# A change to a kernel

A Trainium2 kernel in raw Bass. Each change is traced through the code before it is run; then its result is given, and at the end why.

## The inputs

From the reference program:

~~~python
D_MODEL = 1024
BATCH = 1
SEQ = 1024
DEPTH = 2
DEC_BATCH = 1
DEC_SEQ = 64
PAST_LEN = 256
CHUNK = 64
Q_BLOCK = 128
N_EVEN = (DEPTH + 1) // 2
N_ODD = DEPTH // 2
HEAD_DIM = 64
H_A = 4
DK_A = HEAD_DIM
DV_A = 2 * HEAD_DIM
H_B = 8
DK_B = HEAD_DIM
H_C = D_MODEL // HEAD_DIM
C_PAST_CHUNKS = 8
C_BAND_PAST = C_PAST_CHUNKS * CHUNK
REL_CLIP = 256
D_FF = 4 * D_MODEL
NORM_EPS = 1e-6
A_QK = H_A * 2 * DK_A
A_V = H_A * DV_A
B_QK = H_B * DK_B
D_IN_EVEN = 2 * A_QK + A_V + 3 * B_QK + H_B
D_MIX = A_V + B_QK
NEG_INF = -1e30
kernel_name = 'hybrid_streaming_encoder_step'
_drawn_inputs = setup_inputs
def setup_inputs(seed: int = 0) -> dict:
    key = jax.random.key(seed)
    ks = jax.random.split(key, 32)
    def nrm(k, shape, scale=1.0):
        return scale * jax.random.normal(k, shape, jnp.float32)
    w_c = min(C_BAND_PAST, PAST_LEN)
    return {
        'x_prompt': nrm(ks[0], (BATCH, SEQ, D_MODEL)),
        'x_sample': nrm(ks[1], (DEC_BATCH, DEC_SEQ, D_MODEL)),
        'cache_a_k': nrm(ks[2], (N_EVEN, DEC_BATCH, PAST_LEN, H_A, 2 * DK_A)),
        'cache_a_v': nrm(ks[3], (N_EVEN, DEC_BATCH, PAST_LEN, H_A, DV_A)),
        'cache_b_k': nrm(ks[4], (N_EVEN, DEC_BATCH, PAST_LEN, H_B, DK_B)),
        'cache_b_v': nrm(ks[5], (N_EVEN, DEC_BATCH, PAST_LEN, H_B, DK_B)),
        'cache_b_logf': jax.nn.log_sigmoid(2.0 + nrm(ks[6], (N_EVEN, DEC_BATCH, PAST_LEN, H_B), 0.5)),
        'cache_c_k': nrm(ks[7], (N_ODD, DEC_BATCH, w_c, H_C, HEAD_DIM)),
        'cache_c_v': nrm(ks[8], (N_ODD, DEC_BATCH, w_c, H_C, HEAD_DIM)),
        'w_in_even': nrm(ks[9], (N_EVEN, D_MODEL, D_IN_EVEN), D_MODEL ** -0.5),
        'b_forget': 2.0 + nrm(ks[10], (N_EVEN, H_B), 0.1),
        'lam_q1': nrm(ks[11], (N_EVEN, DK_A), 0.1),
        'lam_k1': nrm(ks[12], (N_EVEN, DK_A), 0.1),
        'lam_q2': nrm(ks[13], (N_EVEN, DK_A), 0.1),
        'lam_k2': nrm(ks[14], (N_EVEN, DK_A), 0.1),
        'subln_g': 1.0 + nrm(ks[15], (N_EVEN, DV_A), 0.05),
        'w_out_even': nrm(ks[16], (N_EVEN, D_MIX, D_MODEL), D_MIX ** -0.5),
        'w_in_odd': nrm(ks[17], (N_ODD, D_MODEL, 3 * D_MODEL), D_MODEL ** -0.5),
        'rel_bias': nrm(ks[18], (N_ODD, H_C, 2 * REL_CLIP + 1), 0.5),
        'w_out_odd': nrm(ks[19], (N_ODD, D_MODEL, D_MODEL), D_MODEL ** -0.5),
        'g_pre_mix': 1.0 + nrm(ks[20], (DEPTH, D_MODEL), 0.05),
        'g_post_mix': 1.0 + nrm(ks[21], (DEPTH, D_MODEL), 0.05),
        'g_pre_ffn': 1.0 + nrm(ks[22], (DEPTH, D_MODEL), 0.05),
        'g_post_ffn': 1.0 + nrm(ks[23], (DEPTH, D_MODEL), 0.05),
        'w_ffn_up': nrm(ks[24], (DEPTH, D_MODEL, D_FF), D_MODEL ** -0.5),
        'w_ffn_down': nrm(ks[25], (DEPTH, D_FF, D_MODEL), D_FF ** -0.5),
    }
def setup_inputs(seed=0):
    import zlib
    import numpy as np
    out = dict(_drawn_inputs(seed))
    spreads = {}
    factors = {}
    for name, (base, spread) in spreads.items():
        noise = np.random.default_rng([zlib.crc32(name.encode()), seed]).standard_normal(out[name].shape)
        drawn = base * np.exp(spread * noise) if base else spread * noise
        out[name] = __import__('jax').numpy.asarray(drawn.astype(out[name].dtype))
    for name, factor in factors.items():
        out[name] = (out[name] * factor).astype(out[name].dtype)
    return out
~~~

## The kernel

This version passes the check below. Parts that the changes do not touch are left out, as marked.

~~~python
import concourse.bass as bass
from concourse import mybir
from contextlib import ExitStack, contextmanager
P = 128
D_MODEL, D_FF = 1024, 4096
KT_D = D_MODEL // P
N_PROMPT, N_SAMPLE, N_CACHE = 1024, 64, 256
TOK = N_PROMPT + N_SAMPLE
CHUNKS = [(0, 384), (384, 384), (768, 320)]
GROUPS = 8
FF_GROUPS = 8
KCOLS = N_PROMPT + N_CACHE + N_SAMPLE
# ... lines 13 to 15 left out
ORDER = [7, 6, 5, 4, 3, 2, 1, SAMPLE, 0]
S_AT = [24, 18, 12, 8, 4, 0, 0, 0, 0]
NEG = -1e30
EPS = 1e-6
LAM_INIT = 0.2
N_MM = 3 * KT_D
# ... lines 22 to 28 left out
def key_tiles(kind, b):
    _, k0, n, _ = block_of(kind, b)
# ... lines 31 to 34 left out
        self.what, self.block, self.m, self.tiles, self.engine = what, block, m, tiles, engine
# ... lines 36 to 58 left out
        u.bank = n % 2
        u.prev = flat[n - 2] if n >= 2 else None
    return slots, flat, count
USES = {k: bank_uses(k) for k in "ABC"}
class Section:
    def __init__(self, kind, layer, reps, per, units=0, att="", g0=0, proj=False, f=0, last=False, nxt=0):
        self.kind, self.layer, self.reps, self.per = kind, layer, reps, per
        self.units = units
        self.att, self.g0, self.proj = att, g0, proj
        self.f, self.last, self.nxt = f, last, nxt
        self.base, self.unit, self.loaded = {}, 0, 0
    def at(self, i, name, k=0):
        v = self.base.get(name, 0) + k
        return v if self.reps == 1 else i * self.per.get(name, 0) + v
# ... lines 73 to 76 left out
STAGE = [0, 1, 2, 0]
def stage_loads(units):
    return {f"ld{s}": 16 * sum(STAGE[u] == s for u in units) for s in range(3)}
def add(*counts):
# ... lines 81 to 86 left out
def make_sections():
    out = []
    triple, quad = stage_loads(range(3)), stage_loads(range(4))
    def attention(layer, kind, g0, reps, proj):
        _, flat, count = USES[kind]
# ... lines 92 to 97 left out
        if proj:
            per = add(per, dict(D=9, evA=9, whi=3, wlo=3, kc=16, ost=16), triple)
        else:
            per = add(per, dict(whi=1, wlo=1, ld0=16, os0=64, os1=48, ohi=8, olo=8))
        out.append(Section("ATT", layer, reps, per, units=3 * proj, att=kind, g0=g0, proj=proj))
    for layer in (0, 1):
        n = 4 if layer == 0 else 3
        out.append(Section("T0", layer, 1, add(dict(D=3 * n, evA=3 * n, whi=3, wlo=3, kc=16), triple), units=n))
# ... lines 106 to 112 left out
        out.append(Section("OUT", layer, 1, add(dict(D=24, evA=24, whi=8, wlo=8), quad, quad), units=8))
        for f, reps in ((0, 1), (1, FF_GROUPS - 2), (FF_GROUPS - 1, 1)):
            last = f == FF_GROUPS - 1
            nxt = 4 if not last else 3 if layer == 0 else 0
            per = add(dict(D=36, evA=12, evD=24, uhi=12, um=12, uu=12, whi=4 + nxt, wlo=4 + nxt), quad, stage_loads(range(nxt)))
            out.append(Section("FF", layer, reps, per, units=8, f=f, last=last, nxt=nxt))
    base, unit, loaded = add(dict(whi=4, wlo=4), quad, {name: 1 for name in FROM_ONE}), 0, 4
    for s in out:
# ... lines 121 to 123 left out
        base = add(base, {name: v * s.reps for name, v in s.per.items()})
    assert base["wlo"] == unit == loaded
    return out, base, unit
SECTIONS, TOTALS, UNITS = make_sections()
def section(kind, layer, last=False):
    return next(s for s in SECTIONS if s.kind == kind and s.layer == layer and (not last or s.last))
# ... lines 130 to 149 stand in the diff
        return t % 12 // 4, t % 4 == 0 and t < 12
    return t // KT_D, t % KT_D == 0
NORM_ON = 9
def build_program(nc, x_in, w_in, gains_in, subg_in, bf_in, lam_in, kcache, vcache, logf_cache, alibi, rel_bias,
                  ident_in, identb_in, tri_in, y_out, k_out, v_out, logf_out, vband_out):
# ... lines 155 to 157 left out
    with ctx:
# ... lines 159 to 167 left out
        XH, XL = own("XH", [P, 8 * TOK], f32r), own("XL", [P, 8 * TOK], f32r)
# ... lines 169 to 176 left out
        ST, RS = own("ST", [P, 3]), own("RS", [P, 3])
# ... lines 178 to 181 left out
        XRES, _ = place("XRES", r, [P, 8 * TOK])
        U, _ = place("U", r, [P, 8 * TOK], f32r)
        ACC, z = place("ACC", r + xb, [P, 8 * TOK])
# ... lines 185 to 188 left out
        TS, _ = place("TS", z2, [P, 2, 384])
# ... lines 190 to 220 left out
        ps = ctx.enter_context(nc.psum_tensor("ps", [P, 8, 512], f32))
        def semaphore(name):
            return ctx.enter_context(nc.semaphore("s_" + name))
        names = ("D evA evD "
                 "ld0 ld1 ld2 whi wlo "
                 "qkhi qklo kc vc kst vst bias cm "
                 "S ttr nm ex ri cs comb "
                 "xpe xA xD "
                 "ms rs on2 "
                 "ost os0 os1 ohi olo "
                 "uhi um uu").split()
# ... lines 232 to 238 stand in the diff
            if not isinstance(value, int) or value > 0:
                eng.wait_ge(sem[name], value)
        @contextmanager
        def runs(eng, sec):
            if sec.reps == 1:
                yield None
            else:
                with eng.Fori(0, sec.reps, 1) as i:
                    yield i
        def ct(buf, c, k, n=1):
            o, w = CHUNKS[c]
            return buf[:, 8 * o + k * w:8 * o + (k + n) * w]
        def gain(which, k):
            j = KT_D * GAINS.index(which) + k
# ... lines 253 to 259 stand in the diff
            wait(eng, "fst", 48)
        def transposed(use, bank):
            rows = [P if use.what == "V" and t != SAMPLE + 2 else N_SAMPLE if use.what == "V" else t[1] for t in use.tiles]
            first = use.tiles[0] if use.what == "V" else use.tiles[0][0] // P
            buf = V[:, :, :] if use.what == "V" else PT[:, use.m, :, :]
            full = sum(n == P for n in rows)
            out = []
            if full:
                out.append((buf[:, first:first + full, :].rearrange("p t q -> p (t q)"), bank[:, 0:full * P]))
            if full < len(rows):
                last = use.tiles[-1] if use.what == "V" else first + full
                out.append((buf[0:N_SAMPLE, last, :], bank[0:N_SAMPLE, full * P:(full + 1) * P]))
            return out
        @block.sync
        def _(sp):
            def load_unit(sec, i, k, u, prev):
                n = sec.pick(i, sec.loaded + k, sec.per["wlo"])
                wait(sp, "wlo", sec.pick(i, sec.loaded + k - prev + 1, sec.per["wlo"]))
# ... lines 278 to 293 left out
            for sec in SECTIONS:
                if sec.kind == "T0":
                    wait(sp, "uu", sec.at(None, "uu"))
# ... lines 297 to 309 left out
                elif sec.kind == "ATT":
# ... lines 311 to 313 left out
                    with runs(sp, sec) as i:
                        g = sec.pick(i, sec.g0, 1)
                        wait(sp, "ttr", sec.at(i, "ttr"))
# ... lines 317 to 325 left out
                        wait(sp, "xpe", sec.at(i, "xpe"))
                        sp.dma_start(V[:, 8:10, :], vcache[g, :, :, :]).then_inc(sem["vc"], 16)
                        wait(sp, "evA", sec.at(i, "evA"))
# ... lines 329 to 368 left out
        def _(pool):
            def lo_unit(sec, i, k, u):
                pool.wait_ge(sem["whi"], sec.pick(i, sec.loaded + k + 1, sec.per["wlo"]))
                pool.tensor_tensor(WL[u][:, :], WS[STAGE[u]][:, :], WH[u][:, :].bitcast(f32), ALU.subtract)\
                    .then_inc(sem["wlo"], 1)
            def norm(n, c, what):
                o, w = CHUNKS[c]
                cols = slice(8 * o, 8 * (o + w))
                if what == "post_load" and n in (2, 4):
                    pool.wait_ge(sem["D"], section("FF", n // 2 - 1, True).at(None, "D", 12 + 8 * (c + 1)))
                    pool.wait_ge(sem[f"xst{c}"], 16 * (n - 1))
                    pool.dma_start(ct(XRES, c, 0, 8), x_scr[n - 2][:, cols]).then_inc(sem[f"xl{c}"], 16)
                elif what in ("post_pow", "pre_pow"):
                    j = JOBS.index((n, c, what[:-4]))
                    pool.wait_ge(sem["st"], j + 1)
                    full = w // P
                    ins = pool.tensor_tensor(RS[:, 0:full], ST[:, 0:full], halfpow[:, 0:full], ALU.pow)
                    if w % P:
                        h = w % P
                        ins = pool.tensor_tensor(RS[0:h, full:full + 1], ST[0:h, full:full + 1], halfpow[0:h, 0:1], ALU.pow)
# ... lines 389 to 410 stand in the diff
            def sum_square(n, t):
                c, first = square_of(n, t)
                o, w = CHUNKS[c]
                pool.wait_ge(sem["sqo"], SQUARES * (n - 1) + t + 1)
                if first:
                    pool.tensor_copy(PSO[:, o:o + w], SQ[:, t % 2, 0:w]).then_inc(sem["sum"], 1)
                else:
                    pool.wait_ge(sem["sum"], SQUARES * (n - 1) + t)
                    pool.tensor_tensor(PSO[:, o:o + w], PSO[:, o:o + w], SQ[:, t % 2, 0:w], ALU.add).then_inc(sem["sum"], 1)
            first = Section("START", 0, 1, dict(wlo=4))
            for c, (o, w) in enumerate(CHUNKS):
                pool.dma_start(ct(XRES, c, 0, 8), x_in[:, 8 * o:8 * (o + w)]).then_inc(sem[f"xl{c}"], 16)
# ... lines 423 to 427 left out
            for c in range(3):
                norm(0, c, "pre_pow")
                norm(0, c, "pre_lo")
                if c == 1:
                    lo_unit(first, None, 3, 3)
            for sec in SECTIONS:
                if sec.kind == "T0":
                    for s in range(9):
                        if s >= 6:
                            lo_unit(sec, None, s - 6, s - 6)
                        if sec.layer == 1:
                            norm_at(2, NORM_ON + s)
                elif sec.kind == "ATT":
# ... lines 441 to 444 left out
                    with runs(pool, sec) as i:
# ... lines 446 to 457 left out
                        if not sec.proj:
                            lo_unit(sec, i, 0, 3)
                            for o in range(8):
                                pool.wait_ge(sem["ohi"], sec.at(i, "ohi", o + 1))
                                src = (QT, VT)[o % 2] if o < 7 else OT
                                for c, (t0, w) in enumerate(CHUNKS):
                                    ins = pool.tensor_tensor(ct(XL, c, o), src[:, t0:t0 + w], ct(XH, c, o).bitcast(f32), ALU.subtract)
                                ins.then_inc(sem["olo"], 1)
                elif sec.kind == "OUT":
                    n = 1 + 2 * sec.layer
                    pool.wait_ge(sem["D"], sec.at(None, "D", 1))
                    for c, (t0, w) in enumerate(CHUNKS):
                        if n == 3:
                            pool.wait_ge(sem[f"xst{c}"], 32)
                        src = x_in if n == 1 else x_scr[1]
# ... lines 473 to 481 stand in the diff
                            if t >= 8:
                                lo_unit(sec, i, t - 8, t - 8)
                            if sec.f == 0:
                                norm_at(1 + 2 * sec.layer, NORM_ON + t)
                        for t in range(12):
# ... lines 487 to 496 stand in the diff
        @block.scalar
        def _(act):
            def hi_unit(sec, i, k, u, uses, release):
                st = STAGE[u]
                act.wait_ge(sem[f"ld{st}"], sec.at(i, f"ld{st}", 16 * uses))
                wait(act, "D", release)
                act.copy(WH[u][:, :], WS[st][:, :]).then_inc(sem["whi"], 1)
            def norm(n, c, what):
                w = CHUNKS[c][1]
                if what == "pre_sq":
# ... lines 507 to 518 stand in the diff
            def square(n, t, src):
                wait(act, "sum", SQUARES * (n - 1) + t - 1)
                return act.activation(SQ[:, t % 2, 0:CHUNKS[square_of(n, t)[0]][1]], src, ACT.Square)
            def empty_qkv(s, bank):
                c, u = s // 3, s % 3
                t0, w = CHUNKS[c]
                if u == 0:
                    act.activation(QT[:, t0:t0 + w], bank[:, 0:w], ACT.Copy, scale=0.125).then_inc(sem["evA"], 1)
                elif u == 1 and c < 2:
                    act.copy(KT[:, t0:t0 + w], bank[:, 0:w]).then_inc(sem["evA"], 1)
                elif u == 1:
                    act.copy(KT[:, t0:N_PROMPT], bank[:, 0:N_PROMPT - t0])
                    act.copy(KT[:, N_PROMPT + N_CACHE:], bank[:, N_PROMPT - t0:w]).then_inc(sem["evA"], 1)
                else:
                    act.copy(VT[:, t0:t0 + w], bank[:, 0:w]).then_inc(sem["evA"], 1)
# ... lines 534 to 537 left out
            for c in range(3):
                norm(0, c, "pre_sq")
            norm(0, 0, "pre_hi")
            hi_unit(first, None, 3, 3, 2, 0)
            act.wait_ge(sem["rbias"], 16)
            act.copy(RB1[:, 383:767], RB0[:, 129:513][:, ::-1]).then_inc(sem["rel"], 1)
            act.copy(RB1[:, 767:768], RB0[:, 128:129]).then_inc(sem["rel"], 1)
            act.copy(RB1[:, 0:383], RB0[:, 512:513].to_broadcast([16, 383])).then_inc(sem["rel"], 1)
            act.wait_ge(sem["const"], 96)
            act.wait_ge(sem["rels"], 16)
            for sec in SECTIONS:
                if sec.kind == "T0":
# ... lines 550 to 558 left out
                    if sec.layer == 0:
                        for c, (t0, w) in enumerate(CHUNKS):
                            act.wait_ge(sem["D"], 10 + c)
                            act.activation(ZF[:, t0:t0 + w], ps[0:8, (9 + c) % 2, 0:w], ACT.Identity, bias=bF[:, 0:1])\
                                .then_inc(sem["evA"], 1)
# ... lines 564 to 569 left out
                elif sec.kind == "ATT":
# ... lines 571 to 574 left out
                    with runs(act, sec) as i:
                        def empty(use):
                            act.wait_ge(sem["xpe"], sec.at(i, "xpe", use.n + 1))
                            bank = ps[:, 6 + use.bank, :]
                            if use.what == "OT":
                                q0 = block_of(kind, use.block)[0]
                                w = N_SAMPLE if use.block == SAMPLE else P
                                if kind == "A":
                                    act.activation(OT[:, q0:q0 + w], bank[:, 0:w], ACT.Copy, scale=subg[:, 0:1]).then_inc(sem["xA"], 1)
                                else:
                                    act.copy(OT[:, q0:q0 + w], bank[:, 0:w]).then_inc(sem["xA"], 1)
                                return
                            for dst, src in transposed(use, bank):
                                ins = act.copy(dst, src)
                            ins.then_inc(sem["xA"], 1)
# ... lines 590 to 606 left out
                        def output_hi(o):
# ... lines 608 to 613 left out
                            for c, (t0, w) in enumerate(CHUNKS):
                                ins = act.copy(ct(XH, c, o), src[:, t0:t0 + w])
                            ins.then_inc(sem["ohi"], 1)
                        wait(act, "S", sec.at(i, "S"))
                        act.wait_ge(sem["evA"], sec.at(i, "evA"))
                        act.copy(Qh[:, 0:TOK], QT[:, :]).then_inc(sem["qkhi"], 1)
                        act.wait_ge(sem["kc"], sec.at(i, "kc"))
                        act.copy(Kh[:, :], KT[:, :]).then_inc(sem["qkhi"], 1)
# ... lines 622 to 649 left out
                elif sec.kind == "OUT":
                    for t in range(24):
# ... lines 652 to 654 left out
                        square(1 + 2 * sec.layer, t, ps[:, t % 6, 0:w]).then_inc(sem["sqo"], 1)
                        act.copy(ct(ACC, c, 4 * q + u), ps[:, t % 6, 0:w]).then_inc(sem["evA"], 1)
# ... lines 657 to 660 left out
                else:
                    with runs(act, sec) as i:
                        for t in range(12):
# ... lines 664 to 668 left out
                            act.activation(TU[:, t % 2, 0:w], ps[:, t % 6, 0:w], ACT.Relu).then_inc(sem["evA"], 1)
                            act.wait_ge(sem["evA"], sec.at(i, "evA", t + 1))
                            if sec.f == 0:
                                act.wait_ge(sem[f"xst{c}"], 16 * (1 + 2 * sec.layer))
                            act.activation(ct(U, c, u), TU[:, t % 2, 0:w], ACT.Square).then_inc(sem["uhi"], 1)
                            if c == 2:
                                hi_unit(sec, i, u, u, 2 if u == 3 else 1, sec.at(i, "D", t + 1))
                            if sec.f == 0:
                                norm_at(1 + 2 * sec.layer, NORM_ON + t)
                        for t in range(12):
                            c, u = t // 4, t % 4
                            for v in (2 * t, 2 * t + 1) if sec.last else ():
                                act.wait_ge(sem["evD"], sec.at(i, "evD", v + 1))
                                square(2 + 2 * sec.layer, v, ct(ACC, c, v % 8)).then_inc(sem["sqo"], 1)
# ... lines 683 to 685 left out
                            if sec.last:
                                norm_at(2 + 2 * sec.layer, t - 3)
                    if sec.last and sec.layer == 1:
                        for tick in range(NORM_ON, LAST_TICK + 1):
                            norm_at(4, tick)
        @block.vector
        def _(dve):
            def norm(n, c, what):
                part, step = what.split("_")
# ... lines 695 to 702 stand in the diff
                    full, h = w // P, w % P
                    dve.wait_ge(sem["sta"], j + 1)
                    wait(dve, "pw", j)
                    ins = dve.tensor_scalar(ST[:, 0:full], ps[:, 6 + j % 2, 0:full], 1.0 / D_MODEL, EPS, ALU.mult, ALU.add)
                    if h:
                        ins = dve.tensor_scalar(ST[0:h, full:full + 1], ps[0:h, 6 + j % 2, full:full + 1], 1.0 / D_MODEL, EPS, ALU.mult, ALU.add)
                    ins.then_inc(sem["st"], 1)
                    dve.wait_ge(sem["pw"], j + 1)
                    wait(dve, "rb", j)
                    for q in range(full + (h > 0)):
                        v = P if q < full else h
                        ins = dve.tensor_scalar(DG[0:v, q * P:q * P + v], ident[0:v, 0:v], RS[0:v, q:q + 1], None, ALU.mult)
                    ins.then_inc(sem["dg"], 1)
                elif step in ("x", "h"):
                    src = ACC if step == "x" else XRES
                    dve.wait_ge(sem["rb"], j + 1)
                    if step == "h" and n:
                        dve.wait_ge(sem["xuP"], nth_of(n, c, "post") + 1)
                        dve.wait_ge(sem["xuD"], nth_of(n, c, "post") + 1)
# ... lines 722 to 737 stand in the diff
                    norm(n, c, what)
            for name in ("ttr", "xD"):
                dve.nop().then_inc(sem[name], 1)
            dve.wait_ge(sem["const"], 96)
            dve.tensor_scalar(subg[:, :], subg[:, :], 1.0 - LAM_INIT, None, ALU.mult).then_inc(sem["lam"], 1)
# ... lines 743 to 745 left out
            for sec in SECTIONS:
                if sec.kind == "T0" and sec.layer == 0:
                    dve.wait_ge(sem["fl"], 80)
                    for k in range(2):
                        dve.tensor_tensor_reduce(out=LQ[:, 2 * k, :], in0=LQ[:, 2 * k, :], in1=LQ[:, 2 * k + 1, :],
                                                 scale=1.0, scalar=0.0, op0=ALU.mult, op1=ALU.add,
                                                 accum_out=LP[:, k:k + 1]).then_inc(sem["lamdot"], 1)
                    dve.wait_ge(sem["evA"], 12)
# ... lines 754 to 757 left out
                    dve.tensor_tensor(nlam[:, :], LP[:, 1:2], LP[:, 0:1], ALU.subtract).then_inc(sem["lam"], 1)
                    dve.wait_ge(sem["lam"], 2)
                    dve.tensor_scalar(nlam[:, :], nlam[:, :], -LAM_INIT, None, ALU.add).then_inc(sem["lam"], 1)
                    dve.wait_ge(sem["flog"], 1)
                    for t0, t1, to in ((0, N_PROMPT, 0), (N_PROMPT, TOK, N_PROMPT + N_CACHE)):
                        dve.scalar_tensor_tensor(out=LF[:, to:to + t1 - t0], in0=ZF[:, t0:t1], scalar=0.0, in1=FA[:, t0:t1],
                                                 op0=ALU.min, op1=ALU.subtract).then_inc(sem["flogf"], 1)
                    dve.wait_ge(sem["flogf"], 2)
                    dve.wait_ge(sem["fabs"], 2)
                    for t0, t1 in ((0, N_PROMPT), (N_PROMPT, KCOLS)):
                        dve.tensor_tensor_scan(NC[:, t0:t1], ZZ[:, t0:t1], LF[:, t0:t1], 0.0, ALU.add, ALU.subtract)\
# ... lines 769 to 772 left out
                elif sec.kind == "ATT":
# ... lines 774 to 778 left out
                    with runs(dve, sec) as i:
                        def scores(s, m):
                            _, _, n, b0 = block_of(kind, ORDER[s])
                            q = 2 * (s % 2) + m
                            dve.wait_ge(sem["S"], sec.at(i, "S", 2 * s + m + 1))
                            dve.memset(hold[:, :], 0.0)
                            dve.tensor_tensor_reduce(
                                out=PR[:, s % 2, m, 0:n], in0=ps[:, 2 + 2 * m:4 + 2 * m, :].rearrange("p b n -> p (b n)")[:, 0:n],
                                in1=BIAS[:, 0 if kind == "A" else m, b0:b0 + n], scale=1.0, scalar=-3.0e38,
                                op0=ALU.add, op1=ALU.max, accum_out=M[:, q:q + 1]).then_inc(sem["ttr"], 1)
                            dve.wait_ge(sem["ttr"], sec.at(i, "ttr", 2 * s + m + 1))
                            dve.tensor_scalar(NM[:, q:q + 1], M[:, q:q + 1], -1.0, None, ALU.mult).then_inc(sem["nm"], 1)
                        def set_free(s):
                            if s < 2:
                                wait(dve, "xpe", sec.at(i, "xpe"))
                            else:
                                last = [use for use in USES[kind][1] if use.what == "T" and use.block == ORDER[s - 2]][-1]
                                dve.wait_ge(sem["xpe"], sec.at(i, "xpe", last.n + 1))
                        def empty(use, s):
                            dve.wait_ge(sem["xpe"], sec.at(i, "xpe", use.n + 1))
                            bank = ps[:, 6 + use.bank, :]
                            if use.what != "PV":
                                for dst, src in transposed(use, bank):
                                    ins = dve.tensor_copy(dst, src)
                                ins.then_inc(sem["xD"], 1)
# ... lines 804 to 806 left out
                            if kind != "A":
                                dve.tensor_scalar(ON[:, 0:64], bank[:, 0:64], RI[:, q:q + 1], None, ALU.mult)
                                dve.tensor_scalar(ON[:, 64:P], bank[:, 64:P], RI[:, q + 1:q + 2], None, ALU.mult).then_inc(sem["xD"], 1)
                                return
                            dve.tensor_scalar(ON[:, :], bank[:, 0:P], RI[:, q:q + 1], None, ALU.mult).then_inc(sem["xD"], 1)
                            dve.wait_ge(sem["xD"], sec.at(i, "xD", use.nth))
                            dve.tensor_tensor_reduce(out=SQ[:, 0, 0:P], in0=ON[:, :], in1=ON[:, :], scale=1.0 / P, scalar=EPS,
                                                     op0=ALU.mult, op1=ALU.add, accum_out=MS[:, k % 2:k % 2 + 1]).then_inc(sem["ms"], 1)
                        def sums(s):
# ... lines 816 to 818 left out
                            if kind == "A":
# ... lines 820 to 823 left out
                                dve.scalar_tensor_tensor(out=PR[:, s % 2, 0, 0:n], in0=PR[:, s % 2, 1, 0:n], scalar=CS[:, s % 2:s % 2 + 1],
                                                         in1=PR[:, s % 2, 0, 0:n], op0=ALU.mult, op1=ALU.add).then_inc(sem["comb"], 1)
# ... lines 826 to 829 left out
                        dve.tensor_tensor(Ql[:, 0:TOK], QT[:, :], Qh[:, 0:TOK].bitcast(f32), ALU.subtract).then_inc(sem["qklo"], 1)
                        dve.wait_ge(sem["qkhi"], sec.at(i, "qkhi", 2))
                        dve.tensor_tensor(Kl[:, :], KT[:, :], Kh[:, :].bitcast(f32), ALU.subtract).then_inc(sem["qklo"], 1)
                        dve.wait_ge(sem["bias"], sec.at(i, "bias", sec.per["bias"]))
                        if kind == "C":
                            for m in range(2):
                                dve.memset(BIAS[0:64, m, C_BAND - 64:C_BAND], NEG)
                                ins = dve.memset(BIAS[64:P, m, 0:64], NEG)
                            ins.then_inc(sem["cm"], 1)
# ... lines 839 to 860 left out
                elif sec.kind == "OUT":
                    for t in range(24):
                        norm_at(1 + 2 * sec.layer, t - 15)
                elif sec.kind == "FF":
                    with runs(dve, sec) as i:
                        for t in range(12):
                            c, u = t // 4, t % 4
                            w = CHUNKS[c][1]
                            dve.wait_ge(sem["evA"], sec.at(i, "evA", t + 1))
# ... lines 870 to 872 left out
                            dve.tensor_tensor(ct(U, c, 4 + u), TS[:, t % 2, 0:w], ct(U, c, u).bitcast(f32), ALU.subtract)\
                                .then_inc(sem["uu"], 1)
                            if sec.f == 0:
                                norm_at(1 + 2 * sec.layer, NORM_ON + t)
                        for t in range(12):
                            c, u = t // 4, t % 4
# ... lines 879 to 890 stand in the diff
                        for tick in range(NORM_ON, LAST_TICK + 1):
                            norm_at(4, tick)
        @block.tensor
        def _(pe):
            def norm(n, c, what):
                part, step = what.split("_")
                w, j = CHUNKS[c][1], JOBS.index((n, c, part))
                if step == "stat":
                    if part == "post":
                        src = PSO[:, CHUNKS[c][0]:CHUNKS[c][0] + w]
                        pe.wait_ge(sem["sum"], SQUARES * (n - 1) + (12 + 4 * (c + 1) if n % 2 else 8 * (c + 1)))
                    else:
                        src = PSX[:, 0:w]
# ... lines 904 to 910 stand in the diff
                    ins.then_inc(sem["sta"], 1)
                else:
                    pe.wait_ge(sem["dg"], j + 1)
                    for q in range(-(-w // P)):
                        v = min(P, w - q * P)
                        ins = pe.matmul(ps[:, 6 + j % 2, q * P:q * P + v], ones[0:v, :], DG[0:v, q * P:q * P + v], start=True, stop=True)
                    ins.then_inc(sem["rb"], 1)
            def norm_at(n, tick):
                for c, what in norm_pieces("pe", n, tick):
                    norm(n, c, what)
            def product(bank, w, c, slot, k, m, src, tiles, lo):
                t, p = m // 3, m % 3
# ... lines 923 to 932 stand in the diff
            def h_ready(n, c):
                pe.wait_ge(sem["hlD"], nth_of(n, c, "pre") + 1)
                pe.wait_ge(sem["hlP"], nth_of(n, c, "pre") + 1)
            for name in ("S", "xpe"):
                pe.nop().then_inc(sem[name], 1)
            pe.wait_ge(sem["ones"], 2)
            norm(0, 0, "pre_stat")
            norm(0, 0, "pre_bc")
            norm(0, 1, "pre_stat")
            for sec in SECTIONS:
                if sec.kind == "T0":
                    for s in range(3 * sec.units):
                        c, u = (s // 3, s % 3) if s < 9 else (s - 9, 3)
                        if s >= 2:
                            pe.wait_ge(sem["evA"], sec.at(None, "evA", s - 1))
                        else:
                            wait(pe, "evD", sec.at(None, "evD", s - 5))
                        if c == 0:
# ... lines 951 to 966 stand in the diff
                            wait(pe, "ttr", sec.at(i, "ttr", 2 * (s - 1) + m + 1 if s else 0))
                            if s == 0:
                                pe.wait_ge(sem["qklo"], sec.at(i, "qklo", 2))
                            rows = slice(64 * m, 64 * m + 64)
                            for b, o in enumerate(range(0, n, 512)):
                                w = min(512, n - o)
                                out = ps[:, 2 + 2 * m + b, :]
# ... lines 974 to 979 left out
                                ins = pe.matmul(out[:, 0:w], Ql[rows, q], Kh[rows, k], start=False, stop=True)
                            ins.then_inc(sem["S"], 1)
                        def use_bank(use, s):
                            if use.prev is None:
                                wait(pe, "xA", sec.at(i, "xA"))
                                wait(pe, "xD", sec.at(i, "xD"))
                            else:
                                name = "x" + use.prev.engine
                                pe.wait_ge(sem[name], sec.at(i, name, use.prev.nth))
                            bank = ps[:, 6 + use.bank, :]
                            if use.what == "V":
                                pe.wait_ge(sem["evA"], sec.at(i, "evA"))
                                for k, t in enumerate(use.tiles):
                                    t0, v = (t * P, P) if t < 8 else (N_PROMPT, N_SAMPLE)
                                    ins = pe.transpose(bank[0:v, k * P:(k + 1) * P], VT[:, t0:t0 + v], ident[:, :])
                            elif use.what == "T":
                                k, st = s - 1, (s - 1) % 2
# ... lines 997 to 1000 left out
                                for n, (o, v, _) in enumerate(use.tiles):
                                    ins = pe.transpose(bank[0:v, n * P:(n + 1) * P], PR[:, st, use.m, o:o + v], ident[:, :])
                            elif use.what == "OT":
# ... lines 1004 to 1009 left out
                                ins = pe.transpose(bank[:, 0:P], ON[:, :], ident[:, :])
                            else:
# ... lines 1012 to 1017 left out
                                for m in range(1 if kind == "A" else 2):
                                    f = slice(0, P) if kind == "A" else slice(64 * m, 64 * m + 64)
                                    for n, (o, v, t) in enumerate(use.tiles):
                                        ins = pe.matmul(bank[:, f], PT[0:v, m, o // P, :], V[0:v, t, f],
                                                        start=n == 0, stop=n == len(use.tiles) - 1)
                            ins.then_inc(sem["xpe"], 1)
                        for s in range(11):
                            uses = USES[kind][0][s]
                            last = 23 if s and S_AT[min(s, 8)] < 12 else 10
                            early = [use for use in uses if use.what in ("T", "V")]
                            at = {use: 1 + last * k // len(early) for k, use in enumerate(early)}
                            at.update({use: N_MM for use in uses if use not in early})
                            if s < 9 and sec.proj:
                                c, u = s // 3, s % 3
                                if s == 0:
                                    pe.wait_ge(sem["evA"], sec.at(i, "evA"))
                                elif s >= 2:
                                    pe.wait_ge(sem["evA"], sec.at(i, "evA", s - 1))
                                if c == 0:
                                    weights(sec, i, u)
                            for m in range(N_MM + 1):
# ... lines 1039 to 1044 left out
                                if s < 9 and sec.proj and m < N_MM:
                                    ins = product(ps[:, s % 2, :], CHUNKS[c][1], c, u, 0, m, XH, KT_D, (XL, 0))
                                    if m == N_MM - 1:
                                        ins.then_inc(sem["D"], 1)
                elif sec.kind == "OUT":
                    pe.wait_ge(sem["evA"], sec.at(None, "evA"))
                    for name in ("ttr", "xA", "xD", "olo"):
                        pe.wait_ge(sem[name], sec.at(None, name))
                    for t in range(24):
                        q, c, u = t // 12, t % 12 // 4, t % 4
                        if t >= 6:
# ... lines 1056 to 1063 stand in the diff
                            c, u = t // 4, t % 4
                            if t >= 6 or sec.f == 0:
                                pe.wait_ge(sem["evA"], sec.at(i, "evA", t - 5))
                            else:
                                pe.wait_ge(sem["evD"], sec.at(i, "evD", t - 5))
                            if c == 0:
# ... lines 1070 to 1078 stand in the diff
                                weights(sec, i, 4 + u)
                            if u == 0:
                                pe.wait_ge(sem["uu"], sec.at(i, "uu", 4 * (c + 1)))
                            for v in (2 * t, 2 * t + 1):
                                if v < 6:
                                    pe.wait_ge(sem["evA"], sec.at(i, "evA", 7 + v))
                                else:
                                    pe.wait_ge(sem["evD"], sec.at(i, "evD", v - 5))
# ... lines 1087 to 1096 stand in the diff
    import ml_dtypes
    import concourse.bacc as bacc
    from concourse.bass_utils import run_bass_kernel_spmd as run
    a = {name: np.asarray(v) for name, v in inputs.items()}
    def feature_major(x):
# ... lines 1102 to 1169 left out
~~~

## The check

Each version is built for the chip and then run in the instruction-level simulator with its race detector on. The run must end, and the outputs must be finite and agree with the reference within bounds. A version can fail by a data race, a semaphore race, a deadlock, NaN or inf, wrong values, a read of memory that it has not written, or a refusal by the build. The simulator fills memory that was never written with NaN and refuses most reads of bytes that still belong to an earlier tile.

## Change 1, to the kernel above

~~~diff
--- before.py
+++ after.py
@@ -130,20 +130,22 @@
 NORMS = {0: dict(pre=("pre_mix", 0)), 1: dict(post=("post_mix", 0), pre=("pre_ffn", 0)),
          2: dict(post=("post_ffn", 0), pre=("pre_mix", 1)), 3: dict(post=("post_mix", 1), pre=("pre_ffn", 1)),
          4: dict(post=("post_ffn", 1))}
-JOBS = [(n, c, part) for n in range(5) for c in range(3) for part in ("post", "pre") if part in NORMS[n]]
+JOBS = [(n, c, part) for n in range(5)
+        for c, part in ((0, "post"), (0, "pre"), (1, "post"), (2, "post"), (1, "pre"), (2, "pre")) if part in NORMS[n]]
 GAINS = [(which, layer) for which in ("pre_mix", "post_mix", "pre_ffn", "post_ffn") for layer in (0, 1)]
 def nth_of(n, c, part):
     return [j for j in JOBS if j[2] == part].index((n, c, part))
 PLAN = {
-    "act": [(2, "pre_sq"), (5, "pre_hi")],
-    "dve": [(1, "post_diag"), (2, "post_x"), (3, "pre_red"), (4, "pre_diag"), (5, "pre_h"), (6, "pre_lo")],
-    "pe": [(1, "post_stat"), (2, "post_bc"), (4, "pre_stat"), (5, "pre_bc")],
-    "pool": [(0, "post_load"), (1, "post_pow"), (2, "post_x"), (4, "pre_pow"), (6, "pre_lo")],
+    "act": [("pre_sq", 2, 7, 10), ("pre_hi", 5, 10, 13)],
+    "dve": [("post_diag", 0, 4, 8), ("post_x", 1, 5, 9), ("pre_red", 3, 8, 11), ("pre_diag", 4, 9, 12),
+            ("pre_h", 5, 10, 13), ("pre_lo", 6, 11, 14)],
+    "pe": [("post_stat", 0.5, 4.5, 8.5), ("post_bc", 1.5, 5.5, 9.5), ("pre_stat", 4.5, 9.5, 12.5), ("pre_bc", 5.5, 10.5, 13.5)],
+    "pool": [("post_load", 0, 4, 8), ("post_pow", 0, 4, 8), ("post_x", 1, 6, 9), ("pre_pow", 4, 9, 12), ("pre_lo", 6, 11, 14)],
 }
-LAST_TICK = 4 * 2 + 6
+LAST_TICK = 14
 def norm_pieces(engine, n, tick):
-    return [(c, what) for c in range(3) for at, what in PLAN[engine]
-            if 4 * c + at == tick and what.split("_")[0] in NORMS[n]]
+    out = [(c, what) for what, *at in PLAN[engine] for c in range(3) if at[c] == tick and what.split("_")[0] in NORMS[n]]
+    return sorted(out, key=lambda p: JOBS.index((n, p[0], p[1].split("_")[0])))
 SQUARES = 3 * KT_D
 def square_of(n, t):
     if n % 2:
@@ -232,7 +234,7 @@
         sem = {n: semaphore(n) for n in names}
         sem.update({n: semaphore(n) for n in (
             "xl0 xl1 xl2 xst0 xst1 xst2 "
-            "sqo sum sqx ps sta st pw dg rb xs xuD xuP hs hh hlD hlP az").split()})
+            "sqo sum sqx ps sta st pw dg rb xs xuD xuP hs hh hlD hlP").split()})
         sem.update({n: semaphore(n) for n in "const pad ones fabs fexp flog fl flogf fscan fst lamdot lamexp lam rbias rel rels toep vb".split()})
         block = ctx.enter_context(nc.Block())
         def wait(eng, name, value):
@@ -253,7 +255,8 @@
             return G[:, j:j + 1]
         def norms_over(eng, first_attention):
             n = 0 if first_attention.layer == 0 else 2
-            for name in ("hh", "hlD", "hlP"):
+            wait(eng, "hh", 2 * nth_of(n, 2, "pre") + 2)
+            for name in ("hlD", "hlP"):
                 wait(eng, name, nth_of(n, 2, "pre") + 1)
             for c in range(3):
                 wait(eng, f"xst{c}", 16 * n)
@@ -389,22 +392,18 @@
                     ins.then_inc(sem["pw"], 1)
                 elif what == "post_x":
                     j = nth_of(n, c, "post")
-                    pool.wait_ge(sem["xs"], j + 1)
+                    pool.wait_ge(sem["xs"], 2 * j + 1)
                     pool.wait_ge(sem[f"xl{c}"], 16 * (n + 1))
-                    pool.tensor_tensor(ct(XRES, c, 5, 3), ct(XRES, c, 5, 3), ct(ACC, c, 5, 3), ALU.add).then_inc(sem["xuP"], 1)
+                    pool.tensor_tensor(ct(XRES, c, 0, 4), ct(XRES, c, 0, 4), ct(ACC, c, 0, 4), ALU.add).then_inc(sem["xuP"], 1)
                     pool.wait_ge(sem["xuP"], j + 1)
                     pool.wait_ge(sem["xuD"], j + 1)
                     dst = y_out if n == 4 else x_scr[n - 1]
                     pool.dma_start(dst[:, cols], ct(XRES, c, 0, 8)).then_inc(sem[f"xst{c}"], 16)
                 elif what == "pre_lo":
                     j = nth_of(n, c, "pre")
-                    pool.wait_ge(sem["hh"], j + 1)
-                    pool.tensor_tensor(ct(XL, c, 4, 4), ct(ACC, c, 4, 4), ct(XH, c, 4, 4).bitcast(f32), ALU.subtract)\
+                    pool.wait_ge(sem["hh"], 2 * j + 1)
+                    pool.tensor_tensor(ct(XL, c, 0, 4), ct(ACC, c, 0, 4), ct(XH, c, 0, 4).bitcast(f32), ALU.subtract)\
                         .then_inc(sem["hlP"], 1)
-                    if n in (1, 3):
-                        pool.wait_ge(sem["hlP"], j + 1)
-                        pool.wait_ge(sem["hlD"], j + 1)
-                        pool.memset(ct(ACC, c, 0, 8), 0.0).then_inc(sem["az"], 1)
             def norm_at(n, tick):
                 for c, what in norm_pieces("pool", n, tick):
                     norm(n, c, what)
@@ -473,9 +472,9 @@
                         pool.dma_start(ct(XRES, c, 0, 8), src[:, 8 * t0:8 * (t0 + w)]).then_inc(sem[f"xl{c}"], 16)
                     for t in range(24):
                         sum_square(n, t)
+                        norm_at(n, t - 15)
                         if t % 12 >= 8:
                             lo_unit(sec, None, 4 * (t // 12) + t % 4, t % 4)
-                        norm_at(n, t - 15)
                 else:
                     with runs(pool, sec) as i:
                         for t in range(12):
@@ -487,10 +486,9 @@
                             if sec.last:
                                 sum_square(2 + 2 * sec.layer, 2 * t)
                                 sum_square(2 + 2 * sec.layer, 2 * t + 1)
+                                norm_at(2 + 2 * sec.layer, t - 3)
                             if t >= 8 and t - 8 < sec.nxt:
                                 lo_unit(sec, i, 4 + t - 8, t - 8)
-                            if sec.last:
-                                norm_at(2 + 2 * sec.layer, t - 3)
                     if sec.last and sec.layer == 1:
                         for tick in range(NORM_ON, LAST_TICK + 1):
                             norm_at(4, tick)
@@ -507,12 +505,15 @@
                     if n == 0:
                         act.wait_ge(sem[f"xl{c}"], 16)
                     else:
+                        act.wait_ge(sem["xuP"], nth_of(n, c, "post") + 1)
+                    act.activation(ct(ACC, c, 0, 4), ct(XRES, c, 0, 4), ACT.Square).then_inc(sem["sqx"], 1)
+                    if n:
                         act.wait_ge(sem["xuD"], nth_of(n, c, "post") + 1)
-                        act.wait_ge(sem["xuP"], nth_of(n, c, "post") + 1)
-                    act.activation(ct(ACC, c, 0, 8), ct(XRES, c, 0, 8), ACT.Square).then_inc(sem["sqx"], 1)
+                    act.activation(ct(ACC, c, 4, 4), ct(XRES, c, 4, 4), ACT.Square).then_inc(sem["sqx"], 1)
                 elif what == "pre_hi":
-                    act.wait_ge(sem["hs"], nth_of(n, c, "pre") + 1)
-                    act.copy(ct(XH, c, 0, 8), ct(ACC, c, 0, 8)).then_inc(sem["hh"], 1)
+                    for h in range(2):
+                        act.wait_ge(sem["hs"], 2 * nth_of(n, c, "pre") + h + 1)
+                        act.copy(ct(XH, c, 4 * h, 4), ct(ACC, c, 4 * h, 4)).then_inc(sem["hh"], 1)
             def norm_at(n, tick):
                 for c, what in norm_pieces("act", n, tick):
                     norm(n, c, what)
@@ -695,8 +696,10 @@
                 w = CHUNKS[c][1]
                 j = JOBS.index((n, c, "pre" if step == "lo" else part))
                 if step == "red":
-                    wait(dve, "sta", j)
-                    dve.wait_ge(sem["sqx"], nth_of(n, c, "pre") + 1)
+                    k = nth_of(n, c, "pre")
+                    if k:
+                        dve.wait_ge(sem["sta"], [m for m, job in enumerate(JOBS) if job[2] == "pre"][k - 1] + 1)
+                    dve.wait_ge(sem["sqx"], 2 * k + 2)
                     dve.tensor_reduce(PSX[:, 0:w], ct(ACC, c, 0, 8).rearrange("p (k w) -> p w k", k=8), AX.X, ALU.add)\
                         .then_inc(sem["ps"], 1)
                 elif step == "diag":
@@ -722,16 +725,15 @@
                     for k in range(KT_D):
                         ins = dve.scalar_tensor_tensor(out=ct(ACC, c, k), in0=ct(src, c, k), scalar=gain(NORMS[n][part], k),
                                                        in1=ps[:, 6 + j % 2, 0:w], op0=ALU.mult, op1=ALU.mult)
-                    if step == "h":
-                        ins.then_inc(sem["hs"], 1)
-                    else:
-                        ins.then_inc(sem["xs"], 1)
-                        dve.wait_ge(sem["xs"], nth_of(n, c, "post") + 1)
+                        if k % 4 == 3:
+                            ins.then_inc(sem["hs" if step == "h" else "xs"], 1)
+                    if step == "x":
+                        dve.wait_ge(sem["xs"], 2 * nth_of(n, c, "post") + 2)
                         dve.wait_ge(sem[f"xl{c}"], 16 * (n + 1))
-                        dve.tensor_tensor(ct(XRES, c, 0, 5), ct(XRES, c, 0, 5), ct(ACC, c, 0, 5), ALU.add).then_inc(sem["xuD"], 1)
+                        dve.tensor_tensor(ct(XRES, c, 4, 4), ct(XRES, c, 4, 4), ct(ACC, c, 4, 4), ALU.add).then_inc(sem["xuD"], 1)
                 elif step == "lo":
-                    dve.wait_ge(sem["hh"], nth_of(n, c, "pre") + 1)
-                    dve.tensor_tensor(ct(XL, c, 0, 4), ct(ACC, c, 0, 4), ct(XH, c, 0, 4).bitcast(f32), ALU.subtract)\
+                    dve.wait_ge(sem["hh"], 2 * nth_of(n, c, "pre") + 2)
+                    dve.tensor_tensor(ct(XL, c, 4, 4), ct(ACC, c, 4, 4), ct(XH, c, 4, 4).bitcast(f32), ALU.subtract)\
                         .then_inc(sem["hlD"], 1)
             def norm_at(n, tick):
                 for c, what in norm_pieces("dve", n, tick):
@@ -879,12 +881,14 @@
                             w = CHUNKS[c][1]
                             for v in (2 * t, 2 * t + 1):
                                 dve.wait_ge(sem["D"], sec.at(i, "D", 12 + v + 1))
+                                acc = ct(ACC, c, 2 * u + v % 2)
                                 if sec.f == 0:
-                                    dve.wait_ge(sem["az"], 3 * sec.layer + c + 1)
+                                    for name in ("hlP", "hlD"):
+                                        dve.wait_ge(sem[name], nth_of(1 + 2 * sec.layer, c, "pre") + 1)
+                                    dve.tensor_copy(acc, ps[:, v % 6, 0:w]).then_inc(sem["evD"], 1)
                                 else:
                                     dve.wait_ge(sem["evD"], sec.at(i, "evD", v + 1 - 24))
-                                acc = ct(ACC, c, 2 * u + v % 2)
-                                dve.tensor_tensor(acc, ps[:, v % 6, 0:w], acc, ALU.add).then_inc(sem["evD"], 1)
+                                    dve.tensor_tensor(acc, ps[:, v % 6, 0:w], acc, ALU.add).then_inc(sem["evD"], 1)
                             if sec.last:
                                 norm_at(2 + 2 * sec.layer, t - 3)
                     if sec.last and sec.layer == 1:
@@ -904,7 +908,7 @@
                         pe.wait_ge(sem["ps"], nth_of(n, c, "pre") + 1)
                     if j >= 2:
                         pn, pc, pp = JOBS[j - 2]
-                        pe.wait_ge(sem["xs" if pp == "post" else "hs"], nth_of(pn, pc, pp) + 1)
+                        pe.wait_ge(sem["xs" if pp == "post" else "hs"], 2 * nth_of(pn, pc, pp) + 2)
                     for q in range(-(-w // P)):
                         v = min(P, w - q * P)
                         ins = pe.matmul(ps[0:v, 6 + j % 2, q:q + 1], src[:, q * P:q * P + v], ones[:, 0:1], start=True, stop=True)
@@ -923,10 +927,14 @@
                 wt = (WH, WH, WL)[p][slot][:, (k + t) * P:(k + t + 1) * P]
                 xt = ct((src, lo[0], src)[p], c, t + (0, lo[1], 0)[p])
                 return pe.matmul(bank[:, 0:w], wt, xt, start=m == 0, stop=m == 3 * tiles - 1, skip_group_check=False)
-            def step(bank, c, slot):
+            def step(bank, c, slot, n=None, tick=None):
                 for m in range(N_MM):
+                    if n is not None and m == N_MM // 2:
+                        norm_at(n, tick - 0.5)
                     ins = product(bank, CHUNKS[c][1], c, slot, 0, m, XH, KT_D, (XL, 0))
                 ins.then_inc(sem["D"], 1)
+                if n is not None:
+                    norm_at(n, tick)
             def weights(sec, i, u):
                 per = {"ATT": 3, "FF": 8}.get(sec.kind, 0)
                 pe.wait_ge(sem["wlo"], sec.pick(i, sec.unit + u + 1, per))
@@ -951,16 +959,17 @@
                             weights(sec, None, u)
                         if u == 0:
                             h_ready(2 * sec.layer, c)
-                        step(ps[:, s % 2, :], c, u)
                         if sec.layer == 1:
-                            norm_at(2, NORM_ON + s)
-                        elif s < 3:
+                            step(ps[:, s % 2, :], c, u, 2, NORM_ON + s)
+                        else:
+                            step(ps[:, s % 2, :], c, u)
+                        if sec.layer == 0 and s < 3:
                             norm(0, *((1, "pre_bc"), (2, "pre_stat"), (2, "pre_bc"))[s])
                 elif sec.kind == "ATT":
                     kind = sec.att
                     if sec.g0 % GROUPS == 0:
                         pe.wait_ge(sem["pad"], 2 * (sec.layer + 1))
-                        pe.wait_ge(sem["hs"], nth_of(2 * sec.layer, 2, "pre") + 1)
+                        pe.wait_ge(sem["hs"], 2 * nth_of(2 * sec.layer, 2, "pre") + 2)
                     with runs(pe, sec) as i:
                         def scores(s, m):
                             q0, k0, n, _ = block_of(kind, ORDER[s])
@@ -1056,8 +1065,7 @@
                             pe.wait_ge(sem["evA"], sec.at(None, "evA", t - 5))
                         if c == 0:
                             weights(sec, None, 4 * q + u)
-                        step(ps[:, t % 6, :], c, u)
-                        norm_at(1 + 2 * sec.layer, t - 15)
+                        step(ps[:, t % 6, :], c, u, 1 + 2 * sec.layer, t - 15)
                 else:
                     with runs(pe, sec) as i:
                         for t in range(12):
@@ -1070,9 +1078,10 @@
                                 weights(sec, i, u)
                             if sec.f == 0 and u == 0:
                                 h_ready(1 + 2 * sec.layer, c)
-                            step(ps[:, t % 6, :], c, u)
                             if sec.f == 0:
-                                norm_at(1 + 2 * sec.layer, NORM_ON + t)
+                                step(ps[:, t % 6, :], c, u, 1 + 2 * sec.layer, NORM_ON + t)
+                            else:
+                                step(ps[:, t % 6, :], c, u)
                         for t in range(12):
                             c, u = t // 4, t % 4
                             if c == 0:
@@ -1087,10 +1096,11 @@
                                 for m in range(N_MM // 2):
                                     ins = product(ps[:, v % 6, :], CHUNKS[c][1], c, u, 4 * (v % 2), m, U, 4, (U, 4))
                                 ins.then_inc(sem["D"], 1)
-                            if sec.last:
-                                norm_at(2 + 2 * sec.layer, t - 3)
+                                if sec.last:
+                                    norm_at(2 + 2 * sec.layer, t - 3 if v % 2 else t - 3.5)
                     if sec.last and sec.layer == 1:
                         for tick in range(NORM_ON, LAST_TICK + 1):
+                            norm_at(4, tick - 0.5)
                             norm_at(4, tick)
 def kernel(**inputs):
     import numpy as np
~~~

### Trace

1. Hunks in order.
 - `JOBS` becomes post0, pre0, post1, post2, pre1, pre2 per n. `PLAN` holds a tick per chunk, PE at half ticks, and `norm_pieces` sorts by job.
 - `az` is dropped from the semaphores. `norms_over` waits `hh` at 2k+2.
 - Pool `post_x` takes XRES/ACC slices 0:4, and `pre_lo` takes XL 0:4. The ACC memset goes. `norm_at` moves before `lo_unit` in OUT and FF.
 - ACT: `pre_sq` and `pre_hi` go in two halves (`sqx`, `hh` twice).
 - DVE: `red` has a new `sta` wait, `hs`/`xs` count twice, the add and lo cover 4:8, and FF f=0 copies into ACC.
 - PE: `step` calls `norm_at` mid-group and at its end, with new `hs`/`xs` values.

2. Job numbers. n=0 gives jobs 0-2. n=1 gives 3=post0, 4=pre0, 5=post1, 6=post2, 7=pre1, 8=pre2. n=4 gives 21-23. `st`, `pw`, `dg`, `rb` and `sta` are compared with j+1, so each engine must visit jobs in order.
 - PE stats: 0.5 (3), 4.5 (4, 5 after sorting), 8.5 (6), 9.5 (7), 12.5 (8). Broadcasts: 1.5 (3), 5.5 (4, 5), 9.5 (6), 10.5 (7), 13.5 (8).
 - DVE diag: 0 (3), 4 (4, 5), 8 (6), 9 (7), 12 (8).
 - Pool pow: 0, 4 (4, 5), 8, 9, 12.
 All ascend. `nth_of` keeps chunk order within post and within pre, so its numbers do not move.

3. Are all half ticks visited? OUT: `step(..., t - 15)` runs t-15.5 at mid-group, so t=23 reaches 7.5 and 8. FF f=0 starts with 8.5 (NORM_ON=9). FF last: v even gives t-3.5, so t=11 gives 7.5, then T0 s=0 gives 8.5. The tail for n=4 runs `norm_at(4, tick - 0.5)` from 8.5 to 13.5. None is skipped or repeated.

4. Banks 6 and 7. Stat j waits for job j-2 at `2 * nth_of + 2`, the last `xs` or `hs` of that job. Job 5 on bank 7 waits for post0's second `xs`; job 6 on bank 6 waits for pre0's second `hs`. DVE has then read the broadcast. A norm matmul inside a step's group targets bank 6 or 7, while the open group is in `t % 6` or `s % 2`. The Trainium skill's zero region of a starting matmul is its own bank, so the open sum survives.

5. Back-to-back diags 4 and 5 on DVE. ST is rewritten after `wait(dve, "pw", j)`. DG is rewritten after `wait(dve, "rb", j)`, which is broadcast 4. RS: pow 5 overwrites what diag 4 reads. Pow 5 waits `st` 6, incremented by a DVE instruction queued behind diag 4's. The skill's PSUM page calls VectorE's queue strict FIFO. The kernel's own `dg`, put on only the last of three writes, uses the same completion order.

6. Does the pair hang? In OUT, DVE at tick 4 (t=19) holds diag 5 until broadcast 4, which PE issues mid t=21. PE t=21 waits `evA` 16, and t=20's stats need `ps` (DVE tick 3) and `sum` 20 (pool t=19, before its `norm_at`). None lies behind DVE's hold. In FF last, DVE holds at t=7 with `evD` 16 done; PE broadcasts after v=18, which waits `evD` 13. Free.

7. Pool `norm_at` before `lo_unit`. OUT t=23 runs tick 8: pow 6 waits `st` 7, which needs stat 6 in FF t=0, which waits for weights. Is that a cycle? FF t=0 needs only unit 0 (`sec.unit + u + 1`, u=0), made at pool t=20; units 1 and 2 come at t=21 and t=22. Unit 3 alone is behind pow 6, and PE needs it at t=3. `h_ready(1, 0)` needs tick 6 lo, at t=21. No cycle. FF last, layer 0: `nxt` is 3, lo units at t=8-10, and the blocked pow comes at t=11. Layer 1 has `nxt` 0.

8. ACT blocks. At tick 5 (t=20) `pre_hi` c0 waits `hs`, needing PE mid t=21: not dependent on later ACT work, since `evA` 20 is already out. Tick 7 (t=22) `pre_sq` c1 waits `xuP`, made by pool at t=21; there the sort puts lo c0 first, and that waits `hh`, given at ACT tick 5. Tick 10 (FF t=1): hi c1 before sq c2; hi waits broadcast 10.5 at t=2, whose step needs no later ACT work. `h_ready(1, 1)` at t=4 needs lo c1 at tick 11 (t=2); `h_ready(1, 2)` at t=8 needs tick 14 (t=5). In T0, PE s=5 waits `evA` 4 while ACT may hold at s=4 on hi c2; `evA` 4 comes from s=3. The ACT T0 body is left out, but either order of evacuation and norm leaves that count reachable.

9. ACC in halves. DVE raises `xs` at k=3 and k=7. Pool waits 2j+1 and reads only 0:4; DVE waits 2j+2 for 4:8. ACT squares overwrite ACC 0:4 after `xuP` and 4:8 after `xuD`, each when its reader is finished. `red` waits `sqx` 2k+2. Its PSX overwrite waits for the previous pre stat, the only kind that reads PSX in the printed lines. The store waits both `xuP` and `xuD`.

10. XH/XL. ACT copies half h after `hs` 2k+h+1; pool subtracts 0:4 after `hh` 2j+1, DVE 4:8 after 2j+2. XH chunk c's earlier PE readers: `hs` follows a broadcast issued after those steps, and the skill's TensorE page has matmuls complete in program order.

11. The removed memset. ACC was zeroed, then accumulated; f=0 now writes with `tensor_copy(acc, ps[:, v % 6, 0:w])`, an fp32 PSUM read into SBUF that VectorE may do. All 24 v cover 3 chunks × 8 slices (`2 * u + v % 2`), so nothing is left unwritten at f=1. The copy overwrites h, still read by hi and lo: `hlP` covers pool's 0:4 and, through `hh` 2j+1, ACT's first half; `hlD` followed `hh` 2j+2. Every reader is covered. No printed line still names `az`.

12. U shares offset r with XRES. ACT writes U chunk c after `xst{c}`; h's read of XRES c1 at tick 10 precedes hi c1 at ACT t=1, and U c1 comes at t=4. For c2: hi at t=4, U at t=8. The reload at ticks 0, 4, 8 still waits `D` 12+8(c+1). For c2 that is 36, reached by PE v=23 with no block on pool.

13. Doubled counts elsewhere: `norms_over` uses 2k+2 on `hh`; attention's PE wait uses `2 * nth_of(...) + 2` on `hs`. Each semaphore keeps a single incrementing engine, so no wait can be met by a stray increment.

14. Weighing. No fault was found. The riskiest new access is the f=0 copy into ACC over h, closed by the `hlP`/`hlD` waits; the riskiest order is pow 6 ahead of `lo_unit` 3, closed by weights being waited per unit. Left-out ACT and DVE start-up lines leave some doubt. The forecast is that the version passes.

Verdict before the run: it passes the check (chance of passing: 84 in 100).

### Result

The version failed with a data race.

~~~text
RaceCondition: Single-core race (core 0)
READ(ACC_83) without proper synchronization with prior op WRITE(ACC_83) which is Activation instruction #542, but this READ is only synchronized with Activation instructions through #541.
Prior Instruction I-2437 : ACT TensorCopy out=[dt.float32@ACC_83_set+2688:[[8704, 128], [1, 384]]] in=[dt.float32@ps_set+1536:[[4096, 128], [1, 384]]]  update:S[s_evA]++1
Current Instruction I-4948 : DVE TensorScalarPtr out=[dt.float32@ACC_83_set+2688:[[8704, 128], [1, 384]]] in=[dt.float32@ACC_83_set+2688:[[8704, 128], [1, 384]], dt.float32@G_66_set+23:[[64, 128], [1, 1]], dt.float32@ps_set+3584:[[4096, 128], [1, 384]]] op0=AluOpType.mult reverse0=False op1=AluOpType.mult reverse1=False apply_transpose=False is_tensor_scalar_addr=False is_scalar_tensor_tensor=True is_tensor_tensor_scan=False negate_second_output=False  update:S[s_xs]++1
~~~

## Trying a fix

The read is DVE's `post_x` of chunk 0: ACC offset 2688 is 7 × 384, slice 7, and its `s_xs` update names the step. The prior write is ACT's evacuation copy in OUT at t=15 (q=1, u=3, bank 3, `s_evA`). ACT issues `square(...)`, raising `sqo`, and then that copy. Pool's `sum_square(n, 15)` waits `sqo` 16, which covers only the square, #541, not the copy, #542. Before the change pool's `post_pow` ran at ticks 1, 5, 9; tick 1 came after `sum_square(n, 16)`, whose `sqo` 17 covered the copy. The new `("post_pow", 0, 4, 8)` removed this accidental cover. Chunk 1's t=19 copy has the same gap. DVE can wait for the copy's own count before reading ACC: `evA` 16, 20 or 24 of OUT. Waiting there keeps the new schedule. The even norms read ACC that ACT squared after `evD`, so `sqo` covers them.

~~~diff
--- before.py
+++ after.py
@@ -720,4 +720,6 @@
                     src = ACC if step == "x" else XRES
                     dve.wait_ge(sem["rb"], j + 1)
+                    if step == "x" and n % 2:
+                        dve.wait_ge(sem["evA"], section("OUT", n // 2).at(None, "evA", 12 + 4 * (c + 1)))
                     if step == "h" and n:
                         dve.wait_ge(sem["xuP"], nth_of(n, c, "post") + 1)
~~~

OUT raises `evA` once per t, so 12 + 4(c+1) counts exactly the last copy into chunk c, and ACT's order covers the earlier ones. Pool and later ACT accesses to ACC follow through `xs` and `xuD`. The copies at t=15, 19 and 23 need nothing from the `post_x` that waits, so no cycle arises. All OUT sections have one repetition, so the value is an integer. A second race hidden by the first, in left-out lines or the halved handoffs, is the remaining risk. Chance of passing: 84 in 100.

The patched version passed the check.

The run confirms that ordering the read behind `evA` removes the reported race and leaves no other fault in this check; the patched version was not run on a chip. The patch cures the fault and keeps all the new ticks. Only chunk 0's wait was shown to be needed. Chunk 1's was not tested alone, and chunk 2's is redundant, since DVE reaches tick 9 after its own FF `evA` wait. No further place to mend shows in the printed lines.

## Why change 1 failed

The rule that decides the case is that an access needs a wait that covers the other engine's write. It comes from the message, and the Trainium skill's architecture page calls unsynced concurrent access to the same memory a real hazard.

Before the change DVE's `pw` wait carried the cover, because it stood behind a later square that follows the copy on ACT. PE does not replace it: at t=17, where it broadcasts for chunk 0, its own wait is only `evA` 12.

The copy starts straight behind the square and the chain from there to DVE is long, so a wrong value on a chip is unlikely, but nothing excludes it; not run.

The trace in hindsight. Step 9 left the gap: "ACC in halves" checked only readers and later overwriters inside the norm. It never asked which wait covers ACT's `act.copy(ct(ACC, c, 4 * q + u), ...)` before `post_x` reads it. Step 14's "No fault was found" and its forecast are therefore false, and the access it ranked riskiest, the f=0 copy, is not the one that raced.

Step 2 listed "Pool pow: 0, 4 (4, 5), 8" but tested only job order, not what each earlier tick stopped waiting for.

Steps 6, 7 and 8, which argue that nothing hangs, hold, and the patched version ran to its end.

To carry over. When a change moves a step to an earlier tick, recount which semaphore value the earlier place carries, and check that it still covers every producer of the data read later, especially where one engine raises the awaited semaphore one instruction before its last write.
